# A change to a kernel

A Trainium2 kernel in Tile. Each change is traced through the code before it is run; then its result is given, and at the end why.

## The reference

~~~python
import jax, jax.numpy as jnp
from jax import lax
import numpy as np
D_MODEL = 1024
BATCH = 1
SEQ = 1024
DEPTH = 1
N_MIXERS = 2
D_FF = 4 * D_MODEL
EPS = 1e-6
GLA_HEADS = 4
GLA_DK = D_MODEL // 2
GLA_DV = D_MODEL
GLA_HEAD_K = GLA_DK // GLA_HEADS
GLA_HEAD_V = GLA_DV // GLA_HEADS
GLA_GATE_RANK = 16
GLA_GATE_NORM = 16.0
GLA_CHUNK = 64
GLA_IN = 2 * GLA_DK + 2 * GLA_DV + GLA_GATE_RANK
FOX_HEADS = 16
FOX_HEAD_DIM = D_MODEL // FOX_HEADS
FOX_BLOCK = 128
FOX_IN = 3 * D_MODEL + FOX_HEADS + D_MODEL
kernel_name = "gla_fox_interleaved_hybrid"
def rms_norm(x, g):
    xf = x.astype(jnp.float32)
    y = xf * lax.rsqrt(jnp.mean(xf * xf, axis=-1, keepdims=True) + EPS)
    return (y * g.astype(jnp.float32)).astype(x.dtype)
def sqrelu_mlp(h, w1, w2):
    return jnp.square(jax.nn.relu(h @ w1)) @ w2
def gla_mixer(h, w_in, w_gk_up, b_gk, g_onorm, w_out):
    B, S, _ = h.shape
    C = GLA_CHUNK
    N = S // C
    proj = h @ w_in
    q, k, v, r, gk_low = jnp.split(
        proj, [GLA_DK, 2 * GLA_DK, 2 * GLA_DK + GLA_DV, 2 * GLA_DK + 2 * GLA_DV], axis=-1)
    log_a = jax.nn.log_sigmoid((gk_low @ w_gk_up + b_gk).astype(jnp.float32)) / GLA_GATE_NORM
    def to_chunks(t, dh):
        return t.astype(jnp.float32).reshape(B, N, C, GLA_HEADS, dh).transpose(1, 0, 3, 2, 4)
    qc = to_chunks(q, GLA_HEAD_K) * (GLA_HEAD_K ** -0.5)
    kc = to_chunks(k, GLA_HEAD_K)
    vc = to_chunks(v, GLA_HEAD_V)
    gc = to_chunks(log_a, GLA_HEAD_K)
    causal = jnp.tril(jnp.ones((C, C), dtype=bool))
    def step(state, inp):
        qb, kb, vb, gb = inp
        b = jnp.cumsum(gb, axis=-2)
        o_inter = jnp.einsum('bhck,bhkv->bhcv', qb * jnp.exp(b), state)
        diff = b[:, :, :, None, :] - b[:, :, None, :, :]
        decay = jnp.exp(jnp.where(causal[:, :, None], diff, -jnp.inf))
        attn = jnp.einsum('bhik,bhjk,bhijk->bhij', qb, kb, decay)
        o_intra = jnp.einsum('bhij,bhjv->bhiv', attn, vb)
        b_last = b[:, :, -1:, :]
        k_dec = kb * jnp.exp(b_last - b)
        state = state * jnp.exp(b_last[:, :, 0, :])[..., None] + jnp.einsum('bhck,bhcv->bhkv', k_dec, vb)
        return state, o_inter + o_intra
    state0 = jnp.zeros((B, GLA_HEADS, GLA_HEAD_K, GLA_HEAD_V), jnp.float32)
    _, o = lax.scan(step, state0, (qc, kc, vc, gc))
    o = o.transpose(1, 0, 3, 2, 4).reshape(B, S, GLA_HEADS, GLA_HEAD_V).astype(h.dtype)
    o = rms_norm(o, g_onorm).reshape(B, S, GLA_DV)
    return (o * jax.nn.silu(r)) @ w_out
def fox_mixer(h, w_in, b_f, g_q, g_k, w_out):
    B, S, _ = h.shape
    H, Dh = FOX_HEADS, FOX_HEAD_DIM
    nb = S // FOX_BLOCK
    proj = h @ w_in
    q, k, v, f_logit, o_gate = jnp.split(
        proj, [D_MODEL, 2 * D_MODEL, 3 * D_MODEL, 3 * D_MODEL + H], axis=-1)
    q = rms_norm(q.reshape(B, S, H, Dh), g_q).transpose(0, 2, 1, 3)
    k = rms_norm(k.reshape(B, S, H, Dh), g_k).transpose(0, 2, 1, 3)
    v = v.reshape(B, S, H, Dh).transpose(0, 2, 1, 3)
    log_f = jax.nn.log_sigmoid((f_logit + b_f).astype(jnp.float32))
    c = jnp.cumsum(log_f, axis=1).transpose(0, 2, 1)
    scale = Dh ** -0.5
    key_pos = jnp.arange(S)
    q_blocks = q.reshape(B, H, nb, FOX_BLOCK, Dh).transpose(2, 0, 1, 3, 4)
    c_blocks = c.reshape(B, H, nb, FOX_BLOCK).transpose(2, 0, 1, 3)
    def attend(args):
        qb, cq, blk = args
        s = jnp.einsum('bhqd,bhkd->bhqk', qb, k).astype(jnp.float32) * scale
        s = s + cq[..., None] - c[:, :, None, :]
        q_pos = blk * FOX_BLOCK + jnp.arange(FOX_BLOCK)
        s = jnp.where(key_pos[None, :] <= q_pos[:, None], s, -jnp.inf)
        p = jax.nn.softmax(s, axis=-1)
        return jnp.einsum('bhqk,bhkd->bhqd', p.astype(v.dtype), v)
    o = lax.map(attend, (q_blocks, c_blocks, jnp.arange(nb)))
    o = o.transpose(1, 0, 3, 2, 4).reshape(B, S, D_MODEL)
    return (o * jax.nn.sigmoid(o_gate)) @ w_out
def setup_inputs(seed: int = 0) -> dict:
    key = jax.random.key(seed)
    ks = jax.random.split(key, 24)
    f32 = jnp.float32
    nrm = lambda k, shape, fan_in: jax.random.normal(k, shape, f32) * (fan_in ** -0.5)
    gain = lambda k, n: 1.0 + 0.05 * jax.random.normal(k, (n,), f32)
    return {
        "x": jax.random.normal(ks[0], (BATCH, SEQ, D_MODEL), f32),
        "l0_norm_mix": gain(ks[1], D_MODEL),
        "l0_w_in": nrm(ks[2], (D_MODEL, GLA_IN), D_MODEL),
        "l0_w_gk_up": nrm(ks[3], (GLA_GATE_RANK, GLA_DK), GLA_GATE_RANK),
        "l0_b_gk": 0.1 * jax.random.normal(ks[4], (GLA_DK,), f32),
        "l0_g_onorm": gain(ks[5], GLA_HEAD_V),
        "l0_w_out": nrm(ks[6], (GLA_DV, D_MODEL), GLA_DV),
        "l0_norm_ffn": gain(ks[7], D_MODEL),
        "l0_w_ff1": nrm(ks[8], (D_MODEL, D_FF), D_MODEL),
        "l0_w_ff2": nrm(ks[9], (D_FF, D_MODEL), D_FF),
        "l1_norm_mix": gain(ks[10], D_MODEL),
        "l1_w_in": nrm(ks[11], (D_MODEL, FOX_IN), D_MODEL),
        "l1_b_f": jax.random.uniform(ks[12], (FOX_HEADS,), f32, 1.0, 5.0),
        "l1_g_q": gain(ks[13], FOX_HEAD_DIM),
        "l1_g_k": gain(ks[14], FOX_HEAD_DIM),
        "l1_w_out": nrm(ks[15], (D_MODEL, D_MODEL), D_MODEL),
        "l1_norm_ffn": gain(ks[16], D_MODEL),
        "l1_w_ff1": nrm(ks[17], (D_MODEL, D_FF), D_MODEL),
        "l1_w_ff2": nrm(ks[18], (D_FF, D_MODEL), D_FF),
        "final_norm": gain(ks[19], D_MODEL),
    }
def reference(x, l0_norm_mix, l0_w_in, l0_w_gk_up, l0_b_gk, l0_g_onorm, l0_w_out,
              l0_norm_ffn, l0_w_ff1, l0_w_ff2,
              l1_norm_mix, l1_w_in, l1_b_f, l1_g_q, l1_g_k, l1_w_out,
              l1_norm_ffn, l1_w_ff1, l1_w_ff2, final_norm):
    layers = (
        (l0_norm_mix, (l0_w_in, l0_w_gk_up, l0_b_gk, l0_g_onorm, l0_w_out), l0_norm_ffn, l0_w_ff1, l0_w_ff2),
        (l1_norm_mix, (l1_w_in, l1_b_f, l1_g_q, l1_g_k, l1_w_out), l1_norm_ffn, l1_w_ff1, l1_w_ff2),
    )
    mixers = (gla_mixer, fox_mixer)
    for i in range(DEPTH):
        norm_mix, mix_params, norm_ffn, w1, w2 = layers[i]
        x = x + mixers[i % N_MIXERS](rms_norm(x, norm_mix), *mix_params)
        x = x + sqrelu_mlp(rms_norm(x, norm_ffn), w1, w2)
    return rms_norm(x, final_norm)
_drawn_inputs = setup_inputs
def setup_inputs(seed=0):
    import zlib
    import numpy as np
    out = dict(_drawn_inputs(seed))
    spreads = {}
    factors = {}
    for name, (base, spread) in spreads.items():
        noise = np.random.default_rng([zlib.crc32(name.encode()), seed]).standard_normal(out[name].shape)
        drawn = base * np.exp(spread * noise) if base else spread * noise
        out[name] = __import__('jax').numpy.asarray(drawn.astype(out[name].dtype))
    for name, factor in factors.items():
        out[name] = (out[name] * factor).astype(out[name].dtype)
    return out
~~~

## The kernel

This version passes the check below. Parts that the changes do not touch are left out, as marked.

~~~python
from contextlib import ExitStack
import concourse.bass as bass
import concourse.tile as tile
from concourse import mybir
from concourse._compat import with_exitstack
from concourse.masks import make_identity
F32 = mybir.dt.float32
F32R = mybir.dt.float32r
BF16 = mybir.dt.bfloat16
U16 = mybir.dt.uint16
I32 = mybir.dt.int32
AF = mybir.ActivationFunctionType
ALU = mybir.AluOpType
P = 128
T = 1024
D = 1024
KT = D // P
TT = T // P
H = 4
DV = 256
# ... lines 21 to 34 left out
def hybrid_trunk(ctx: ExitStack, tc: tile.TileContext, x, xT, w_head, w_r, w_gk, w_up,
# ... lines 36 to 39 left out
    dram = ctx.enter_context(tc.tile_pool(name="dram", bufs=1, space=bass.MemoryType.DRAM))
# ... lines 41 to 44 left out
    def new(tag, dtype=F32):
        count[0] += 1
        pool_ = ps if tag in ("mm", "gl") else sb
        return pool_.tile(SHAPE.get(tag, [P, 1024]), dtype, tag=tag, bufs=BUFS[tag], name=f"{tag}{count[0]}")
    def f32(ap):
        return ap.bitcast(F32)
    def mm(o, w, m, start, stop, partial=False):
        pe.matmul(o, w, m, start=start, stop=stop, skip_group_check=partial)
    def mm3(o, whi, wlo, mhi, mlo, start, stop, partial=False):
        mm(o, whi, mhi, start, False, partial)
        mm(o, whi, mlo, False, False, partial)
        mm(o, wlo, mhi, False, stop, partial)
    last = {}
    def split(hi, lo, src):
        last["split"] = act.activation(hi, src, AF.Copy)
        last["low"] = dve.tensor_tensor(lo, src, f32(hi), op=ALU.subtract)
# ... lines 61 to 67 left out
    one, eps, nb_gk = vec[:, 22:23], vec[:, 23:24], vec[:, 24:28]
# ... lines 69 to 76 left out
    top = sb.tile([P, 8 * H], F32, name="top")
    def rstd_of(y, ss, n, cnt):
        m, t = new("st")[:, 0:n], new("st")[:, 0:n]
        act.activation(y, ss, AF.Ln, scale=1.0 / cnt, bias=eps)
        act.activation(y, y, AF.Exp, scale=-0.5)
        dve.tensor_scalar(m, ss, -0.5 / cnt, -0.5 * EPS, op0=ALU.mult, op1=ALU.add)
        if n == 1:
            dve.scalar_tensor_tensor(t, y, y, m, op0=ALU.mult, op1=ALU.mult)
        else:
            dve.tensor_tensor(t, y, y, op=ALU.mult)
            dve.tensor_tensor(t, t, m, op=ALU.mult)
        dve.scalar_tensor_tensor(y, t, 1.5, y, op0=ALU.add, op1=ALU.mult)
    def bc(ap, shape):
        return ap.to_broadcast(shape)
    def run(general):
        stat = {n: sb.tile([P, w], F32, tag=n, bufs=1, name=f"{n}{int(general)}")
                for n, w in dict(ss1=8, rstd1=8, ss2=8, rstd2=8, rstd3=8, tok=32, est=96).items()}
        ss1, rstd1, ss2, rstd2, rstd3 = (stat[n] for n in ("ss1", "rstd1", "ss2", "rstd2", "rstd3"))
        r_sq, r_qs, r_neg, r_ss = (stat["tok"][:, 8 * n:8 * n + 8] for n in range(4))
        e_in, e_out, e_mid = (stat["est"][:, 32 * n:32 * n + 32].rearrange("p (h c) -> p h c", c=TT) for n in range(3))
        def half(hf):
# ... lines 98 to 106 stand in the diff
                return f
            if s_form:
                return (("11", ()), ("t", (("t", "21", ADD, "22"),)), ("t", (("t", "t", SUB, "11"), ("21", "11", SUB, "21"))),
                        ("t", (("t", "12", SUB, "t"),)), ("21", ()), ("12", ()), ("22", ()))
            return (("11", ()), ("t", (("t", "12", SUB, "11"),)), ("t", (("t", "22", SUB, "t"), ("12", "22", SUB, "12"))),
                    ("22", ()), ("12", ()), ("21", ()), ("t", (("t", "21", SUB, "t"),)))
        def kl(tile_):
            return tile_.rearrange("p (k l t) -> p k l t", k=2, l=2)
        class Side:
            def __init__(self, s_form, blocks, eng, temp, made=None, late=False):
                self.s_form, self.form, self.blocks, self.eng, self.temp, self.made = (
                    s_form, form(s_form, late), blocks, eng, temp, made)
                self.first, self.late = lambda n, kh: None, late
            def ap(self, name, kp, n):
                if name == "t" and "t" not in self.blocks:
                    self.blocks["t"] = self.temp()
                return self.blocks[name](kp, n)
            def sums(self, n):
                for kp in (0, 2):
# ... lines 126 to 132 stand in the diff
                out = []
                for kh in range(2):
                    if not self.form[n][1]:
                        self.first(n, kh)
                    v = kl(new("big", F32R))
                    split(v[:, :, 0, :], v[:, :, 1, :], self.ap(self.form[n][0], 2 * kh, 2))
                    out.append(v)
                if self.made:
                    self.made(n, out)
                return out
        def in_tile(tile_):
            v = tile_.rearrange("p (k t) -> p k t", t=512)
            return lambda kp, n: v[:, kp:kp + n, :]
        def in_pair(units):
            vs = [u.rearrange("p (k t) -> p k t", t=512) for u in units]
            return lambda kp, n: vs[kp // 2][:, kp % 2:kp % 2 + n, :]
        W_TAGS = {True: {"11": "wa", "21": "wa", "22": "wb", "12": "wb"},
                  False: {"11": "wb", "12": "wa", "22": "wa", "21": "wb"}}
        def weight_side(s_form, src, eng, first_tag=None, late=False):
            side = Side(s_form, {}, eng, lambda: in_pair([new("wa"), new("wa")]), late=late)
            def load(name):
                tag = first_tag if first_tag and name == "11" else W_TAGS[s_form][name]
                units = [new(tag), new(tag)]
                side.blocks[name] = in_pair(units)
                for kh in range(2):
                    src(int(name[0]) - 1, int(name[1]) - 1, kh, units[kh])
            side.load = load
            return side
# ... lines 161 to 163 left out
        def step(n, lhs, rhs, sink, by_lane=False, between={}, fine=False):
# ... lines 165 to 174 left out
            if by_lane:
                for lane in range(4):
                    for kp in range(4):
                        product(lane, kp)
                        for f in between.get((lane, kp), ()):
                            f()
            elif fine:
                for kp in range(4):
                    for lane in range(4):
                        product(lane, kp)
            else:
                for kh in range(2):
                    for lane in range(4):
                        product(lane, 2 * kh)
                        product(lane, 2 * kh + 1)
        def chunks_of(plan, ops, hooks, sinks, last_by_lane=False, turns={}):
            def operand(i, at):
                which, order = plan[i][2], plan[i][4]
                w, x_ = plan[i][which], plan[i][1 - which]
                made = {}
                for turn in turns.get((i, at), ("W", "n", "x", "X") if which == 0 else ("x", "X", "W", "n")):
                    if callable(turn):
                        turn()
                    elif turn == "x":
                        x_.sums(order[at])
                    elif turn == "X":
                        made[1 - which] = x_.split(order[at])
                    elif turn == "w":
# ... lines 203 to 209 stand in the diff
                if i < len(plan):
                    w = plan[i][plan[i][2]]
                    for name in names[w.s_form]:
                        w.load(name)
            if not ops:
                ops.append(operand(0, 0))
            for i, (_, _, _, sink, order) in enumerate(plan):
                for at, n in enumerate(order):
                    for f in hooks.get((i, at), ()):
                        f()
                    cur = ops.pop(0)
                    if at == 5:
# ... lines 222 to 228 stand in the diff
                        f()
                    here = {k[2:]: v for k, v in hooks.items() if len(k) == 4 and k[:2] == (i, at)}
                    final_step = last_by_lane and (i, at) == (len(plan) - 1, 6)
                    step(n, *cur, sinks.get((i, at), sink), bool(here) or final_step, here, (i, at) in fine_steps)
        fine_steps = set()
        def from_qk(a, b, kh, dst):
            kt = 4 * b + 2 * kh
            d3 = dst.rearrange("p (k f) -> p k f", k=2)
            nc.sync.dma_start(d3[:, :, 0:P], w_head[0, kt // 2].rearrange("p (k n) -> p k n", k=2)[:, :, a * P:a * P + P])
            for k in range(2):
                nc.sync.dma_start(d3[:, k, P:].rearrange("p (h c) -> p h c", c=P),
                                  w_head[1:H, a][:, :, (kt + k) * P:(kt + k + 1) * P].rearrange("h p c -> p h c"))
        def from_v(a, b, kh, dst):
            kt = 4 * b + 2 * kh
            d3 = dst.rearrange("p (k f) -> p k f", k=2)
            for i in range(2):
                h = 2 * a + i
                if h == 0:
                    s3 = w_head[0, kt // 2].rearrange("p (k n) -> p k n", k=2)[:, :, 256:512]
                else:
                    s3 = w_head[h, 2 + b][:, 2 * kh * DV:(2 * kh + 2) * DV].rearrange("p (k n) -> p k n", k=2)
                nc.sync.dma_start(d3[:, :, i * DV:i * DV + DV], s3)
# ... lines 251 to 258 stand in the diff
        xq = Side(False, {}, dve, pair_temp, made=lambda n, tiles: n not in (0, 5) and keep(n, tiles), late=True)
        def scaled(raw, kt):
            return act.activation(raw, raw, AF.Copy, scale=g_mix[:, kt:kt + 1])
        def scaled_split(hi, lo, raw, kt, on_act=True):
            g = g_mix[:, kt:kt + 1]
            if on_act:
                act.activation(hi, raw, AF.Copy, scale=g)
            else:
                dve.tensor_scalar(hi, raw, g, None, op0=ALU.mult)
            dve.scalar_tensor_tensor(lo, raw, g, f32(hi), op0=ALU.mult, op1=ALU.subtract)
        def load_x(name):
            i, j = int(name[0]) - 1, int(name[1]) - 1
            units = [new("vx"), new("vx")]
            xq.blocks[name] = in_pair(units)
            for kh in range(2):
                nc.sync.dma_start(units[kh].rearrange("p (k t) -> p k t", k=2), x_piece(4 * i + 2 * kh, 2, j))
        def scale_x(kh, *names):
            for name in names:
                for kp in (2 * kh, 2 * kh + 1):
                    raw, kt = xq.blocks[name](kp, 1)[:, 0, :], 4 * (int(name[0]) - 1) + kp
                    if name == "11":
                        op = dve.tensor_scalar(raw, raw, g_mix[:, kt:kt + 1], None, op0=ALU.mult)
                    else:
                        op = scaled(raw, kt)
                    if name != "21":
                        order_after(tc, op, last[{"11": "low", "12": "split", "22": "sums"}[name]], wait=False)
        def first():
# ... lines 286 to 288 left out
            with tc.high_priority():
                for kt in range(4):
                    kh, k = kt // 2, kt % 2
                    xr, wr = xq.blocks["11"](kt, 1)[:, 0, :], wqk.blocks["11"](kt, 1)[:, 0, :]
# ... lines 293 to 297 left out
                for kt in range(4):
                    kh, k = kt // 2, kt % 2
                    xr, wr = xq.blocks["11"](kt, 1)[:, 0, :], wqk.blocks["11"](kt, 1)[:, 0, :]
# ... lines 301 to 307 left out
        ops_a = [first()]
# ... lines 309 to 324 left out
        def split_up():
            order_after(tc, act.activation(wus, wur, AF.Copy), last["split"], wait=False)
# ... lines 327 to 329 left out
        box = {}
# ... lines 331 to 336 left out
        def token_rms(ts):
            for t in ts:
                xr = new("g4")
                nc.sync.dma_start(xr, x[t * P:(t + 1) * P, :])
                order_after(tc, act.activation(xr, xr, AF.Square, accum_out=ss1[:, t:t + 1]), last["split"], wait=False)
# ... lines 342 to 348 left out
        def qk_view(a, h):
            if (a, h // 2) not in qk:
                qk[a, h // 2] = new("hq")
            return qk[a, h // 2][:, (h % 2) * T:(h % 2) * T + T]
        def qk_into(n, lane, p_):
            d = qk_view(int(PART[n][0]) - 1, lane)[:, half(int(PART[n][1]) - 1)]
            with tc.high_priority():
                if n in (3, 4, 5):
                    op = dve.tensor_tensor(d, p_, d, op=ALU.add)
                    if n == 5 and lane:
                        order_after(tc, op, last["s1" if lane == 1 else "s1_low"], wait=False)
                else:
                    op = act.activation(d, p_, AF.Copy)
                    if n == 0:
                        order_after(tc, op, last["split"], wait=False)
        v = {}
        def v_into(n, lane, p_):
            a, e = int(PART[n][0]) - 1, int(PART[n][1]) - 1
            t = 4 * e + lane
            if t not in v:
                v[t] = new("vx")
            d, r = v[t][:, half(a)], r_sq[:, t:t + 1]
            with tc.high_priority():
                if n in (3, 4, 5):
                    dve.scalar_tensor_tensor(d, p_, r, d, op0=ALU.mult, op1=ALU.add)
                else:
# ... lines 375 to 392 stand in the diff
            u = new("g4")
            dg, rbc = u[:, 0:512], u[:, 512:1024]
            pb = new("mm")
            for c in range(4):
                cs = slice(c * P, c * P + P)
                dve.tensor_scalar(dg[:, cs], ident, rstd1[:, hf * 4 + c:hf * 4 + c + 1], None, op0=ALU.mult)
                mm(pb[:, cs], ones, dg[:, cs], True, True)
            act.activation(rbc, pb, AF.Copy)
            if hf == 0:
                box["gk"] = new("g4", F32R)
            raw, gk = box["raw"][hf], box["gk"][:, half(hf)]
            dst = raw if hf == 0 else dg
            dve.tensor_tensor(dst, raw, rbc, op=ALU.mult)
            act.activation(gk, dst, AF.Copy)
            dve.tensor_tensor(gk[64:128, :], dst[64:128, :], f32(gk[64:128, :]), op=ALU.subtract)
        def chunks(ap):
            return ap.rearrange("p (c t) -> p c t", t=P)
        def gate_in(h, hf, bank_tag):
            zp = new(bank_tag)
            mm(zp, wus[:, h * P:(h + 1) * P], box["gk"][:, half(hf)], True, True)
            u = new("g4")
            l, r = u[:, 0:512], u[:, 512:1024]
            act.activation(l, zp, AF.Abs, bias=b_gk[:, h:h + 1])
            act.activation(r, zp, AF.Relu, scale=-1.0, bias=nb_gk[:, h:h + 1])
            box["u", h, hf] = l, r
        def gate(h, hf):
            l, r = box.pop(("u", h, hf))
            order_after(tc, act.activation(l, l, AF.Exp, scale=-1.0), last["split"], wait=False)
# ... lines 421 to 425 left out
        def prep_fast(h, hf):
            a_, w = gate(h, hf)
            a, c4 = chunks(a_), slice(4 * hf, 4 * hf + 4)
            qh, kh = (qk_view(n, h)[:, half(hf)] for n in range(2))
            act.activation(e_in[:, h, c4].unsqueeze(2), a[:, :, MID:MID + 1], AF.Exp, scale=-GN)
            pool.tensor_copy(top[:, 8 * h + 4 * hf:8 * h + 4 * hf + 4].unsqueeze(2), a[:, :, P - 1:P])
            dve.tensor_tensor(chunks(w), a, bc(a[:, :, MID:MID + 1], [P, 4, P]), op=ALU.subtract)
            act.activation(a_, w, AF.Exp, scale=GN)
            act.activation(w, w, AF.Exp, scale=-GN)
            pool.tensor_copy(e_out[:, h, c4].unsqueeze(2), chunks(w)[:, :, P - 1:P])
            dve.tensor_tensor(qh, w, qh, op=ALU.mult)
            dve.tensor_tensor(kh, a_, kh, op=ALU.mult)
        at_general = {}
        def prep_general(h, hf):
# ... lines 440 to 444 left out
            at = at_general[hf, h // 2][:, half(h % 2)]
# ... lines 446 to 482 left out
        ops_c = {}
        def operands(c, bank_tag="gl"):
            ah, kd = (new("wa", F32R) for _ in range(2))
            hs, ls = slice(0, 512), slice(512, 1024)
            if general:
                for pair in range(2):
                    src = at_general[c // 4, pair].rearrange("p (h c t) -> p h c t", h=2, c=4)[:, :, c % 4, :]
                    split(two(ah[:, hs], pair), two(ah[:, ls], pair), src)
            else:
                dp = new(bank_tag)
                for h in range(H):
                    kc, qc = (qk_view(n, h)[:, c * P:c * P + P] for n in (1, 0))
                    mm(dp[:, h * P:(h + 1) * P], kc, qc, True, True)
                at = new("at")
                dve.tensor_tensor(chunks(at), chunks(dp), bc(cmask, [P, 4, P]), op=ALU.mult)
                split(ah[:, hs], ah[:, ls], at)
            kp = new(bank_tag)
            for h in range(H):
                pe.transpose(kp[:, h * P:(h + 1) * P], qk_view(1, h)[:, c * P:c * P + P], ident)
            split(kd[:, hs], kd[:, ls], kp)
            ops_c[c] = ah, kd
        def v_split(c):
            vh = [new("wb", F32R) for _ in range(2)]
            for pair in range(2):
                split(vh[pair][:, 0:512], vh[pair][:, 512:1024], v[c][:, half(pair)])
# ... lines 508 to 514 stand in the diff
            for h in range(H):
                mm3(s_[h // 2][:, (h % 2) * DV:(h % 2) * DV + DV], *hl_of(kd, h, P), *hl_of(v[c][h // 2], h % 2, DV), True, True)
            if not general:
                pool.tensor_tensor(e_mid[:, :, c:c + 1], e_out[:, :, c:c + 1], e_in[:, :, c + 1:c + 2], op=ALU.mult)
            if c == 0:
                state["Z"] = new("g4")
            Z = state["Z"]
            S = new("g4")
            with tc.high_priority():
                for pair in range(2):
                    zs = half(pair)
                    if c == 0:
                        dve.tensor_copy(Z[:, zs], s_[pair])
                    for h in (2 * pair, 2 * pair + 1):
                        vs = slice(h * DV, h * DV + DV)
                        if c:
                            g = e_out[:, h, c:c + 1] if general else e_mid[:, h, c - 1:c]
# ... lines 532 to 539 stand in the diff
            on, st = new("g4"), new("st")
            ss, y, m, t2 = (st[:, 4 * n:4 * n + 4] for n in range(4))
            o = [new("gl") for _ in range(2)]
            for h in range(H):
                d = o[h // 2][:, (h % 2) * DV:(h % 2) * DV + DV]
# ... lines 545 to 551 stand in the diff
                    act.activation(on[:, vs], o[h // 2][:, (h % 2) * DV:(h % 2) * DV + DV], AF.Square, accum_out=ss[:, h:h + 1])
                act.activation(y, ss, AF.Ln, scale=r_ss[:, c:c + 1], bias=eps)
                act.activation(y, y, AF.Exp, scale=-0.5)
                dve.tensor_scalar(m, ss, r_ss[:, c:c + 1], EPS, op0=ALU.mult, op1=ALU.add)
                dve.tensor_tensor(t2, y, y, op=ALU.mult)
                dve.scalar_tensor_tensor(t2, t2, -0.5, m, op0=ALU.mult, op1=ALU.mult)
                dve.scalar_tensor_tensor(y, t2, 1.5, y, op0=ALU.add, op1=ALU.mult)
                for h in range(H):
# ... lines 560 to 611 stand in the diff
        xq_split = xq.split
        xq.first = lambda n, kh: scale_x(kh, *{5: ("21",), 1: ("11", "12"), 2: ("22",)}.get(n, ()))
        def remember(n):
            xlive[n] = xq_split(n)
# ... lines 616 to 622 stand in the diff
        def gk_first_out():
            u, pg = new("g4"), box["raw"][0]
            box["raw"] = [u[:, 0:512]]
            act.activation(u[:, 0:512], pg, AF.Copy)
        def x12_load():
            box["x12"] = [new("raw"), new("g4")]
            for kh in range(2):
                nc.sync.dma_start(box["x12"][kh].rearrange("p (k t) -> p k t", k=2), x_piece(2 * kh, 2, 1))
        def x12_split():
            for kh in range(2):
                raw, hi, lo = box["x12"][kh], new("g4", F32R), new("g4" if kh else "raw", F32R)
# ... lines 634 to 652 stand in the diff
            hooks.update({(1, 0, 2, 3): (g(gate_in, 0, 0, "mm"), g(gate_in, 1, 0, "mm")),
                          (1, 0, 3, 3): (g(gate_in, 2, 0, "mm"),),
                          (1, 1, 0, 1): (g(gate_in, 3, 0, "mm"), g(prep_fast, 0, 0)),
# ... lines 656 to 684 stand in the diff
                dve.tensor_reduce(over[:, 0:1], top, axis=mybir.AxisListType.X, op=ALU.max)
                dve.tensor_scalar(over[:, 1:2], over[:, 0:1], RANGE, None, op0=ALU.is_gt)
                pf = new("gl")
                mm(pf[:, 0:1], ones, over[:, 1:2], True, True)
                dve.tensor_copy(flag, pf[:, 0:1])
            if general:
                if c % 4 == 0:
                    for h in range(H):
                        prep_general(h, c // 4)
# ... lines 694 to 717 stand in the diff
        def from_up(c):
            def bring(a, b, kh, dst):
                for k in range(2):
                    k0 = (4 * b + 2 * kh + k) * P
                    nc.sync.dma_start(dst[:, k * 512:k * 512 + 512].rearrange("p (f j) -> p f j", j=P),
                                      w_ff1[8 * c + 4 * a:8 * c + 4 * a + 4, :, k0:k0 + P].rearrange("f p j -> p f j"))
            return bring
        def from_down(c):
            def bring(a, b, kh, dst):
                f0 = 8 * c + 4 * a + 2 * kh
                nc.sync.dma_start(dst.rearrange("p (k n) -> p k n", k=2),
                                  w_ff2[f0:f0 + 2, :, half(b)].rearrange("k p n -> p k n"))
# ... lines 730 to 734 left out
        def onto_x1(n, lane, p_):
            e, dh = int(PART[n][0]) - 1, int(PART[n][1]) - 1
            xd = x1[4 * e + lane][:, half(dh)]
            with tc.high_priority():
                return dve.tensor_tensor(xd, p_, xd, op=ALU.add)
# ... lines 740 to 760 left out
        def transposed(hf, kts):
            for kt in kts:
# ... lines 763 to 765 left out
                p_ = new("mm")
# ... lines 767 to 794 left out
        class Stored:
            s_form = False
            def sums(self, n):
                pass
            def split(self, n):
                out = []
                for kh in range(2):
                    w = new("big", F32R)
                    nc.sync.dma_start(w.bitcast(F32), xw[n][kh])
                    out.append(kl(w))
                return out
# ... lines 806 to 841 left out
        def norm_after(last, e):
            def then(n, lane, p_):
# ... lines 844 to 850 left out
        hooks = {(0, 5, 3, 1): (0, (0, 1)), (0, 5, 3, 3): (0, (2, 3)), (0, 6, 0, 3): (0, (4, 5)), (0, 6, 1, 3): (0, (6, 7)),
                 (1, 0, 2, 3): (1, (0, 1)), (1, 0, 3, 1): (1, (2, 3)), (1, 0, 3, 3): (1, (4, 5)), (1, 1, 0, 1): (1, (6, 7))}
        hooks = {k: (g(transposed, *w),) for k, w in hooks.items()}
        hooks[0, 0, 3, 3] = (g(outputs_T, TT - 1, "mm"),)
# ... lines 855 to 872 left out
def lay_out(inputs):
# ... lines 874 to 878 left out
    wq, wk, wv, wr, wg = (w_in[:, a:b] for a, b in ((0, 512), (512, 1024), (1024, 2048), (2048, 3072), (3072, 3088)))
# ... lines 880 to 888 left out
    w_r = wr.reshape(KT, P, 8, P).transpose(2, 1, 0, 3).reshape(8, P, 1024)
# ... lines 890 to 912 left out
~~~

## The check

Each version is built for the chip and then run in the instruction-level simulator with its race detector on. The run must end, and the outputs must be finite and agree with the reference within bounds. A version can fail by a data race, a semaphore race, a deadlock, NaN or inf, wrong values, a read of memory that it has not written, or a refusal by the build. The simulator fills memory that was never written with NaN and refuses most reads of bytes that still belong to an earlier tile. Tile gives a tile its slot at its first write; tiles of one tag take their slots in the order in which the code first writes them, while other ready work may be reordered; a deadlock over slots is found when the kernel is built. The race detector takes semaphore waits and drains, with what follows from them, as order. Queue order serves between TensorE's matmuls and transposes, except in the row-tile case below; on another engine it does not order a compute instruction's write after an earlier compute instruction's read, whatever the distance. It also counts as data races, when nothing orders them, two engines on one PSUM bank and 32-partition quadrant, reads included; two matmuls from different row tiles of one tiling mode into one bank and quadrant; and two Pool instructions in which different Q7 cores both read or both write the same 16 partitions, the cores being counted from each operand's start partition. A wait on an engine's compute instruction covers its earlier compute instructions. Most reads of SBUF or PSUM bytes last written under another tensor's name are refused, padding included.

## Change 1, to the kernel above

~~~diff
--- before.py
+++ after.py
@@ -98,9 +98,14 @@
             return slice(hf * 512, hf * 512 + 512)
         BANK = "UVUVUWU"
         USUAL, PLAIN = (0, 1, 2, 3, 4, 5, 6), (0, 5, 1, 2, 3, 4, 6)
+        R_FIRST, R_LAST = (0, 5, 2, 4, 6), (1, 3)
         PART = ("11", "22", "12", "12", "22", "11", "21")
         ADD, SUB = ALU.add, ALU.subtract
         def form(s_form, late):
+            if late == "r":
+                return {0: ("11", ()), 5: ("12", ()), 4: ("21", ()), 6: ("22", ()), 1: ("t", ()),
+                        2: ("11", (("t", "21", ADD, "22"), ("21", "11", SUB, "21"), ("11", "t", SUB, "11"))),
+                        3: ("12", (("12", "12", SUB, "11"),))}
             if late:
                 f = [list(e) for e in form(s_form, False)]
                 f[4][1], f[2][1] = f[2][1][1:], f[2][1][:1]
@@ -126,7 +131,7 @@
                     self.first(n, kp // 2)
                     for o, x_, op, y_ in self.form[n][1]:
                         op = self.eng.tensor_tensor(*(self.ap(b, kp, 2) for b in (o, x_, y_)), op=op)
-                        if n == 4 and self.late:
+                        if n == 4 and self.late is True:
                             order_after(tc, op, last["low"], wait=False)
                         last["sum"] = op
             def split(self, n):
@@ -203,7 +208,7 @@
                         w.sums(order[at])
                     elif turn == "W":
                         made[which] = w.split(order[at])
-                    elif at < 6:
+                    elif at + 1 < len(order):
                         w.sums(order[at + 1])
                 return made[0], made[1]
             def load(i, names):
@@ -222,7 +227,7 @@
                         load(i + 1, {True: ("11", "12"), False: ("11", "12", "22")})
                     if at == 6:
                         load(i + 1, {True: ("21", "22"), False: ("21",)})
-                    nxt = (i, at + 1) if at < 6 else (i + 1, 0)
+                    nxt = (i, at + 1) if at + 1 < len(order) else (i + 1, 0)
                     if nxt[0] < len(plan):
                         ops.append(operand(*nxt))
                     for f in hooks.get((i, at, "then"), ()):
@@ -251,8 +256,7 @@
         def x_piece(kt, n, hf):
             return xT[kt * P:(kt + n) * P, half(hf)].rearrange("(k p) t -> p k t", p=P)
         wqk = weight_side(True, from_qk, dve, late=True)
-        xv = [[dram.tile([P, 2048], F32, name=f"xv{n}{kh}{int(general)}") for kh in range(2)] for n in range(8)]
-        X12 = 7
+        xv = [[dram.tile([P, 2048], F32, name=f"xv{n}{kh}{int(general)}") for kh in range(2)] for n in range(7)]
         def keep(n, tiles):
             for kh in range(2):
                 nc.sync.dma_start(xv[n][kh], tiles[kh].rearrange("p k l t -> p (k l t)").bitcast(F32))
@@ -375,18 +379,18 @@
                     box["v"] = act.activation(d, p_, AF.Copy, scale=r)
         class KeptX:
             s_form = False
-            def __init__(self):
-                self.tiles = {}
+            def __init__(self, again=()):
+                self.tiles, self.again = {}, again
             def sums(self, n):
                 pass
             def split(self, n):
                 out = self.tiles[n] = [kl(new("big", F32R)) for _ in range(2)]
                 for kh in range(2):
-                    if n in (0, 5):
+                    if n in self.again:
                         split(out[kh][:, :, 0, :], out[kh][:, :, 1, :], xq.blocks["21" if n else "11"](2 * kh, 2))
                     else:
                         nc.sync.dma_start(out[kh].rearrange("p k l t -> p (k l t)").bitcast(F32), xv[n][kh])
-                if n in (0, 5):
+                if n in self.again:
                     keep(n, out)
                 return out
         def spread_rms(hf):
@@ -508,7 +512,7 @@
             v[c] = vh
         def hl_of(tile_, h, w):
             return [tile_[:, l * 512 + h * w:l * 512 + h * w + w] for l in range(2)]
-        state = {}
+        state, normed_o = {}, {}
         def new_state(c):
             kd = ops_c[c][1]
             s_ = [new("gl") for _ in range(2)]
@@ -532,8 +536,8 @@
                             dve.scalar_tensor_tensor(Z[:, vs], Z[:, vs], g, s_[pair][:, (h % 2) * DV:(h % 2) * DV + DV],
                                                      op0=ALU.mult, op1=ALU.add)
                         g = one if general else e_mid[:, h, c:c + 1]
-                        dve.tensor_scalar(S[:, vs], Z[:, vs], g, None, op0=ALU.mult)
-            state["next"] = S
+                        pool.tensor_scalar(S[:, vs], Z[:, vs], g, None, op0=ALU.mult)
+            state["S"] = S
         def outputs(c):
             ah = ops_c[c][0]
             S = state.get("S")
@@ -545,7 +549,6 @@
                 mm3(d, *hl_of(ah, h, P), *hl_of(v[c][h // 2], h % 2, DV), True, c == 0)
                 if c:
                     mm(d, qk_view(0, h)[:, c * P:c * P + P], S[:, h * DV:h * DV + DV], False, True)
-            state["S"] = state.get("next")
             with tc.high_priority():
                 for h in range(H):
                     vs = slice(h * DV, h * DV + DV)
@@ -560,52 +563,66 @@
                     vs = slice(h * DV, h * DV + DV)
                     dve.scalar_tensor_tensor(on[:, vs], o[h // 2][:, (h % 2) * DV:(h % 2) * DV + DV], y[:, h:h + 1],
                                              rr[c][:, vs], op0=ALU.mult, op1=ALU.mult)
-            ops_c[c] = on
+            normed_o[c] = on
         def outputs_T(c, bank_tag):
-            on = ops_c.pop(c)
+            on = normed_o.pop(c)
             for j in range(2):
                 tp = new(bank_tag)
                 for h in range(H):
                     pe.transpose(tp[:, h * P:(h + 1) * P], on[:, h * DV + j * P:h * DV + j * P + P], ident)
                 for pair in range(2):
                     act.activation(pair_cols(j, pair, c), two(tp, pair), AF.Copy, scale=g_on[:, j:j + 1])
-        wr, wraw, rr, xt_, rbank = {}, {}, {}, {}, {}
-        PLAIN_AT = {(0, 0): 0, (1, 0): 5, (1, 1): 3, (0, 1): X12}
-        def load_wr(a, kq, tag):
-            raw = new(tag)
+        rr, rbank, xt_, wr, stage = {}, {}, {}, {}, {}
+        rw = [dram.tile([P, T], F32, name=f"rw{t}{int(general)}") for t in range(TT)]
+        def silu(t, d, z, tmp):
+            act.activation(tmp, z, AF.Exp, scale=r_neg[:, t:t + 1])
+            act.activation(tmp, tmp, AF.Ln, bias=one)
+            act.activation(tmp, tmp, AF.Exp, scale=-1.0)
+            dve.scalar_tensor_tensor(d, z, r_qs[:, t:t + 1], tmp, op0=ALU.mult, op1=ALU.mult)
+        def r_into(n, lane, p_):
+            a, e = int(PART[n][0]) - 1, int(PART[n][1]) - 1
+            t = 4 * e + lane
+            if n != 5 and lane % 2 == 0:
+                stage[n, lane // 2] = new("raw" if n in (0, 4) else "g4")
+            d = stage[0 if n == 5 else n, lane // 2][:, half(lane % 2)]
+            if n in (0, 2, 4):
+                with tc.high_priority():
+                    act.activation(d, p_, AF.Copy)
+            elif n == 5:
+                with tc.high_priority():
+                    dve.tensor_tensor(d, p_, d, op=ALU.add)
+                silu(t, d, d, p_)
+            else:
+                silu(t, d, p_, d)
+            if n:
+                nc.sync.dma_start(rw[t][:, half(a)], d)
+        def from_r(a, b, kh, dst):
             for k in range(2):
-                nc.sync.dma_start(raw[:, half(k)].rearrange("p (f c) -> p f c", c=P),
-                                  w_r[4 * a:4 * a + 4, :, (2 * kq + k) * P:(2 * kq + k + 1) * P].rearrange("f p c -> p f c"))
-            wraw[a, kq] = raw
-        def split_wr(a, kq):
-            raw = wraw.pop((a, kq))
-            w = kl(new("big", F32R))
-            split(w[:, :, 0, :], w[:, :, 1, :], raw.rearrange("p (k f) -> p k f", k=2))
-            wr[a, kq] = w
-        def load_xt(t, i):
+                k0 = (4 * b + 2 * kh + k) * P
+                nc.sync.dma_start(dst[:, half(k)].rearrange("p (f c) -> p f c", c=P),
+                                  w_r[4 * a:4 * a + 4, :, k0:k0 + P].rearrange("f p c -> p f c"))
+        def load_xt(t, n):
             u = new("wb", F32R)
             u3 = u.rearrange("p (k c) -> p k c", c=P)
             for kh in range(2):
-                src = xv[PLAIN_AT[i, t // 4]][kh].rearrange("p (k t) -> p k t", t=512)
+                src = xv[n][kh].rearrange("p (k t) -> p k t", t=512)
                 nc.sync.dma_start(u3[:, 4 * kh:4 * kh + 4, :].bitcast(F32), src[:, :, (t % 4) * P:(t % 4) * P + P])
-            xt_[t, i] = u3
+            xt_[t, n] = u3
+        def load_r(t):
+            rr[t] = new("big")
+            nc.sync.dma_start(rr[t][:, 0:T], rw[t])
         def r_part(t, n):
-            a, i = (((0, 0), (1, 0), (1, 1), (0, 1)) if t else ((0, 0), (0, 1), (1, 0), (1, 1)))[n]
-            if i == 0:
-                rbank[a] = new("mm")
-            u = xt_[t, i]
-            for k in range(4):
-                kt = 4 * i + k
-                w = wr[a, kt // 2][:, kt % 2]
-                mm3(rbank[a], u[:, 2 * k, :], u[:, 2 * k + 1, :], w[:, 0, :], w[:, 1, :], kt == 0, kt == 7)
-            if i == 1:
-                if t not in rr:
-                    rr[t] = new("raw")
-                s, p_ = rr[t][:, half(a)], rbank[a]
-                act.activation(s, p_, AF.Exp, scale=r_neg[:, t:t + 1])
-                act.activation(s, s, AF.Ln, bias=one)
-                act.activation(s, s, AF.Exp, scale=-1.0)
-                dve.scalar_tensor_tensor(s, p_, r_qs[:, t:t + 1], s, op0=ALU.mult, op1=ALU.mult)
+            if n == R_LAST[0]:
+                rbank[t] = new("mm")
+            u, p_ = xt_.pop((t, n)), rbank[t]
+            for kp in range(4):
+                w = wr[n][kp // 2][:, kp % 2]
+                mm3(p_, u[:, 2 * kp, :], u[:, 2 * kp + 1, :], w[:, 0, :], w[:, 1, :], n == R_LAST[0] and kp == 0,
+                    n == R_LAST[1] and kp == 3, True)
+            d = rr[t][:, half(int(PART[n][0]) - 1)]
+            with tc.high_priority():
+                dve.tensor_tensor(d, p_, d, op=ALU.add)
+            silu(t, d, d, rr[t][:, T:T + 512])
         def g(f, *args):
             return lambda: f(*args)
         xlive = {}
@@ -616,7 +633,7 @@
             return xlive[n]
         xq.split = remember
         xlive[0] = ops_a[0][1]
-        xk = KeptX()
+        xk, xr_ = KeptX((0, 5)), KeptX()
         def gk_first():
             pg = gk_rows(new("mm"), range(KT), lambda kt, hl: xlive[0 if kt < 4 else 5][kt % 4 // 2][:, kt % 2, hl, :], True, True)
             box["raw"] = [pg]
@@ -634,19 +651,23 @@
                 for k in range(2):
                     scaled_split(hi[:, half(k)], lo[:, half(k)], raw[:, half(k)], 2 * kh + k)
                 box["x12"][kh] = hi, lo
-                d = xv[X12][kh].rearrange("p (k l t) -> p k l t", k=2, l=2)
-                for hl in range(2):
-                    nc.sync.dma_start(d[:, :, hl, :], f32(box["x12"][kh][hl]).rearrange("p (k t) -> p k t", k=2))
         def gk_second(part):
             if part == 0:
                 box["raw"].append(gk_rows(new("mm"), range(4, KT), lambda kt, hl: xk.tiles[3][kt % 4 // 2][:, kt % 2, hl, :], True, False))
             else:
                 gk_rows(box["raw"][1], range(4), lambda kt, hl: box["x12"][kt // 2][hl][:, half(kt % 2)], False, True)
         wv = weight_side(True, from_v, dve, late=True)
+        wR = weight_side(True, from_r, pool, late="r")
+        def r_last():
+            for n in R_LAST:
+                wr[n] = wR.split(n)
+                load_xt(4, n)
+            load_r(4)
         fine_steps.add((0, 0))
         hooks = {(0, 1): (gk_first,), (0, 1, "then"): (gk_first_out,), (0, 3): (split_up,),
                  (0, 4): (g(token_rms, range(0, 4)),), (0, 5): (g(token_rms, range(4, 8)),),
                  (1, 0, 0, 3): (g(spread_rms, 0),),
+                 (2, 4): (r_last,),
                  (1, 2): (x12_load,), (1, 4): (x12_split,), (1, 5): (g(gk_second, 0),),
                  (1, 5, 1, 3): (g(gk_second, 1),), (1, 5, 2, 3): (g(spread_rms, 1),)}
         if not general:
@@ -656,29 +677,20 @@
                           (1, 2): (x12_load,),
                           (1, 2, "then"): (g(prep_fast, 1, 0),), (1, 3, "then"): (g(prep_fast, 2, 0),),
                           (1, 4): (), (1, 4, "then"): (g(prep_fast, 3, 0), x12_split),
-                          (1, 5): (g(gk_second, 0),) + tuple(g(load_wr, 0, kq, "wa") for kq in range(4)),
-                          (1, 6): tuple(g(f, a, kq, *tag) for f, a, kq, tag in
-                                        [(split_wr, 0, kq, ()) for kq in range(4)]
-                                        + [(load_wr, 1, kq, ("wa" if kq > 1 else "raw",)) for kq in range(4)]),
+                          (1, 5): (g(gk_second, 0),),
                           (1, 6, 2, 1): (g(gate_in, 0, 1, "mm"), g(prep_fast, 0, 1)),
-                          (1, 6, 3, 1): (g(operands, 0, "mm"),)})
-        chunks_of([(wqk, xq, 0, qk_into, PLAIN), (xk, wv, 1, v_into, PLAIN)], ops_a, hooks, {},
+                          (2, 0, 0, 1): (g(gate_in, 1, 1, "mm"), g(prep_fast, 1, 1)),
+                          (2, 0, 2, 1): (g(gate_in, 2, 1, "mm"),), (2, 0, 3, 1): (g(gate_in, 3, 1, "mm"),),
+                          (2, 1, "then"): (g(prep_fast, 2, 1),), (2, 2, "then"): (g(prep_fast, 3, 1),),
+                          (2, 4, 2, 1): (g(operands, 0, "mm"),)})
+        chunks_of([(wqk, xq, 0, qk_into, PLAIN), (xk, wv, 1, v_into, PLAIN), (xr_, wR, 1, r_into, R_FIRST)], ops_a, hooks, {},
                   turns={(0, 1): ("X", split_gate, "W"), (0, 2): ("x", "X", "w", "W", lambda: last.update(sums=last["split"], s1=last["sum"], s1_low=last["low"]), "n"),
-                         (0, 3): ("W", "x", "X", "n")})
+                         (0, 3): ("W", "x", "X", "n"), (2, 3): ("x", "X", "W", g(wR.sums, 3))})
         last_v = box["v"]
-        if general:
-            for a in range(2):
-                for kq in range(4):
-                    load_wr(a, kq, "wa")
-                    split_wr(a, kq)
-        load_xt(0, 0)
-        load_xt(0, 1)
-        if not general:
-            for kq in range(4):
-                split_wr(1, kq)
+        load_r(0)
         v_split(0)
-        for n in range(4):
-            r_part(0, n)
+        R_PARTS = [(t, n) for t in range(4, TT) for n in R_LAST]
+        r_part(*R_PARTS[0])
         for c in range(TT):
             if c == 4 and not general:
                 over = new("st")
@@ -694,24 +706,22 @@
                 operands(c)
             more = c + 1 < TT
             if more:
-                load_xt(c + 1, 0)
-                load_xt(c + 1, 1)
-                new_state(c)
-                r_part(c + 1, 0)
+                if c + 2 < TT:
+                    load_xt(*R_PARTS[c + 2])
+                if c + 1 < 4:
+                    load_r(c + 1)
+                if R_PARTS[c + 1][1] == R_LAST[0]:
+                    load_r(R_PARTS[c + 1][0])
+                v_split(c + 1)
+                if not general:
+                    operands(c + 1, "mm")
             outputs(c)
             if more:
-                v_split(c + 1)
-                r_part(c + 1, 1)
-                if not general:
-                    if c + 1 < H:
-                        gate_in(c + 1, 1, "gl")
-                        prep_fast(c + 1, 1)
-                    operands(c + 1)
-                r_part(c + 1, 2)
+                new_state(c)
             if c:
                 outputs_T(c - 1, "gl")
             if more:
-                r_part(c + 1, 3)
+                r_part(*R_PARTS[c + 1])
         def from_out(a, b, kh, dst):
             nc.sync.dma_start(dst.rearrange("p (h n) -> p h n", h=2),
                               w_out[4 * b + 2 * a:4 * b + 2 * a + 2, :, half(kh)].rearrange("h p n -> p h n"))
~~~

### Trace

1. The hunks in order.
   - Constants and form: `R_FIRST, R_LAST`, and a `late == "r"` dictionary.
   - `sums`: the ordering test narrows to `self.late is True`.
   - `operand` and `nxt` use `len(order)`.
   - `xv` shrinks from 8 to 7 DRAM entries. `KeptX` gains `again`.
   - State: `normed_o`; S is scaled on `pool`; `state["S"]` is set directly.
   - `outputs` and `outputs_T` use `normed_o`.
   - r is rewritten: `rw` in DRAM, `silu`, `r_into`, `from_r`, `load_xt`, `load_r`, `r_part`. Tags named in its own `new` calls are raw, g4, big, wb and mm.
   - `x12_split` loses its DRAM store. `wR`, `r_last` and the hooks are new, with a third plan entry.
   - The chunk loop is reordered.

2. Is the algebra of the new form right? A tuple is (out, x, op, y). Form 2 gives t = 21+22 = S1, then 21 = 11−21 = S3, then 11 = t−11 = S2. Form 3 gives 12 = 12−11 = A12−S2 = S4. The old S form yields S1, S2, S3, S4 for products 1, 2, 4, 3, so the operands match: product 1 reads "t", 2 reads "11", 4 reads "21", 3 reads "12", 5 the raw 12, 6 the raw 22.

3. Are raw blocks overwritten too early? Trips of `operand(2, at)`:
   - at 0 splits "11"; `n` calls sums(5), which is empty.
   - at 1 splits the raw "12"; `n` calls sums(2), which rewrites t, 21 and 11 after 11 was split.
   - at 2 splits "11" = S2; sums(4) is empty.
   - at 3 uses `("x", "X", "W", g(wR.sums, 3))`: "21" is split, then 12 becomes S4.
   - at 4 splits "22"; 4+1<5 is false, so no sum follows.
   - `r_last` then splits "t" and "12".

   No raw value is needed after its overwrite.

4. The x side. `xr_ = KeptX()` loads `xv[n]` for 0, 5, 2, 4, 6. `xk` has `again` = (0, 5) and stores those two; `made=lambda ... n not in (0, 5) and keep` stores 1, 2, 3, 4, 6. `load_xt` reads 1 and 3. Every index is below 7 and has a writer. X12's only reader was `PLAIN_AT`, now removed.

5. Loads. At (1,5), `load(2, True)` brings 11 and 12; at (1,6) it brings 21 and 22, before `operand(2, 0)`. `from_r` takes K rows `(4*b+2*kh+k)*P` and channel blocks 4a to 4a+3, which matches the w_r layout. Plan 2 never reaches at 5, so no load past the plan is asked for.

6. Output parts. U holds P1, then P1+P6, then +P7, then minus P4. For r:
   - n=0 copies P1 into stage[0].
   - n=5 adds P2, giving tokens 0-3, half 0, finished.
   - n=2 stores U2 for tokens 4-7, half 0.
   - n=4 stores U3 for tokens 4-7, half 1.
   - n=6 finishes tokens 0-3, half 1.

   What is missing is P5 on (half 1, tokens 4-7) and P5+P3 on (half 0, tokens 4-7). `r_part` adds n=1 at PART "22" and n=3 at "12", and the bank keeps P5 between them because start is only at n=1, kp=0. This is exact. The step's own start flags are in lines left out.

7. Does reading `rbank` inside an open group harm it? The Trainium skill, PSUM page, allows a synchronised read of a partial sum, and a matmul without first_mm adds where the bit is set. The tile is its own bank with no second group, and the flag `partial` is True. The DVE read and the following matmuls touch one tile, so the framework places waits.

8. `silu(t, d, d, p_)` puts its temporary in PSUM: ScalarE writes fp32, which is legal, and `scalar_tensor_tensor` then has one PSUM input, within the PSUM page's limit of one for VectorE. For n=6 the scratch is d and z is p_, again one. For `r_part` scratch is `rr[t][:, T:T + 512]`, columns 1024-1535 of a big tile of 2048 (kl needs 2·2·512), disjoint from both halves.

9. Are all `rw` bytes written before a read? load_r(4) is in the hook before step (2,4); n=2 (at 2) and n=4 (at 3) have filled both halves. load_r(0) follows the plan. load_r(1..3) come at c=0..2. load_r(5), (6), (7) come at c=1, 3, 5, where R_PARTS[2], [4], [6] have n=1, before that trip's `r_part`. At c=6 R_PARTS[7]=(7,3) runs, so rr[7] is complete for outputs(7).

10. `load_xt` layout: kh fills u3[4kh:4kh+4] with (k,l) pairs, so u[2k] and u[2k+1] are hi and lo of kp=k; `wr[n][kp // 2][:, kp % 2]` has the same kp. At c=5 R_PARTS[7] is loaded; c=6 loads none. Each key is popped once.

11. Recurrence. outputs(c) reads S of c−1, since new_state(c) now follows it; outputs(0) has c=0 and skips S. new_state(3) reads `e_in[:, :, 4:5]`, filled by prep_fast(h,1), all in plan 2 or at (1,6). `ops_c[c][1]` survives because `on` goes to `normed_o`. The overflow test at c=4 reads `top` after all eight preps. `pool.tensor_scalar` reads Z and a [P,1] scalar in SBUF, so no PSUM operand reaches Pool. All its operands start at partition 0.

12. wR sums on Pool: both inputs are SBUF blocks at partition 0, so each Q7 core keeps its own partitions. Tile orders Pool after Pool through tracked accesses.

13. Could slots deadlock? In wb, at c=0, xt(4,3), v0 (two), xt(5,1) and v1 (two) would be six. With fewer slots v1 waits for v0's release; its readers, outputs(0) and new_state(0), need v0, wa, g4, gl, st and big tiles, none written after v1 in wb, and may be scheduled ahead. The same holds in wa for operands(c+1). In big, four wr tiles stay, plus rr3 to rr6 at c=3, eight in all; rr3's reader depends on no later big tile. load_r(4) may wait for step (2,4)'s operands, whose matmuls need no later big tile. The counts in BUFS are left out.

14. PSUM tags: rbank holds one mm bank between trips and operands(c+1,"mm") takes two. In plan 2, W banks are released by silu's last read, which waits on no later bank. gate_in tiles in g4 free at prep_fast in (2,1) and (2,2), whose Exp is ordered after an already traced split. No cycle appears.

15. General mode: prep_general and operands(c) come at the loop head, `v_split(c+1)` needs only v, and `r_last` is in the common hooks.

16. Weighing: no printed line gives a fault. The riskiest new access is load_r(4) from `rw[4]` amid the plan, closed by the sinks of n=2 and n=4 running before the (2,4) hook. The remaining risk is slot cycles under the unseen BUFS. Forecast: it passes.

Verdict before the run: it passes the check (chance of passing: 73 in 100).

### Result

The version passed the check. It also gave the right result on a Trainium2 chip.

## Why change 1 passed

A near version produced NaN or inf:

~~~text
NonfiniteError: rw00_194 has 65536 nan elements, 50%
~~~

From that version to this one:

~~~diff
--- before.py
+++ after.py
@@ -663,5 +663,4 @@
                 wr[n] = wR.split(n)
                 load_xt(4, n)
-            load_r(0)
             load_r(4)
         fine_steps.add((0, 0))
@@ -689,4 +688,5 @@
                          (0, 3): ("W", "x", "X", "n"), (2, 3): ("x", "X", "W", g(wR.sums, 3))})
         last_v = box["v"]
+        load_r(0)
         v_split(0)
         R_PARTS = [(t, n) for t in range(4, TT) for n in R_LAST]
~~~

The easiest break is reading a `rw` tile back before both halves are stored. `R_FIRST` is (0, 5, 2, 4, 6), so the hook at (2, 4) runs before the step of n=6. PART[6] is "21", so that step's sink stores the second half of rw[0] to rw[3] through `nc.sync.dma_start(rw[t][:, half(a)], d)`. n=5 has stored only their first half.

The near version called `load_r(0)` inside `r_last`, at that hook. `nc.sync.dma_start(rr[t][:, 0:T], rw[t])` then read all of rw[0] while its second half was not yet written. The message fits: `rw00` is token tile 0 of the fast pass, and 128 × 512 = 65536 elements is 50% of [128, 1024].

This version places `load_r(0)` after `chunks_of`, behind n=6. The framework's tracked accesses order a read only after writes already issued in the code, so no wait could have repaired the early read. `load_r(4)` may stay in the hook: PART[2] = "12" and PART[4] = "22" give both halves of tokens 4 to 7, before n=6. The deciding rule comes from the code's order, together with the check's NaN fill of unwritten memory.

The trace in hindsight. The forecast was right. Step 9 decided it: "load_r(0) follows the plan", with load_r(4) allowed earlier because n=2 and n=4 fill both halves; step 6 supplies that n=6 finishes tokens 0-3, half 1. Step 16 names load_r(4) as riskiest, while the near version failed on load_r(0), which step 9 had already closed. 

Steps 13 and 14 rested on the unseen `BUFS`, and step 6 left the step's own start flags to left-out lines. The pass settles the slot doubt for the build, and the correct result on the chip supports the partial-sum read of step 7.

To carry over. When a result is staged in DRAM by halves and read back whole, list which product of the plan stores each half and confirm that the read-back stands in the code after the last of them; a hook keyed `(i, at)` runs before that step's sink.
